# A change to a kernel

A Trainium2 kernel in Tile. Each change is traced through the code before it is run; then its result is given, and at the end why.

## The inputs

From the reference program:

~~~python
D_MODEL = 1024
BATCH = 1
SEQ = 1024
DEPTH = 1
GM_WIDTH = 1024
GM_GROUPS = 8
GM_GROUP_DIM = GM_WIDTH // GM_GROUPS
GM_CHUNK = 128
MLA_HEADS = 16
MLA_NOPE = 64
MLA_ROPE = 32
MLA_V = 64
MLA_Q_LORA = 384
MLA_KV_LORA = 256
ROPE_THETA = 10000.0
Q_BLOCK = 128
MEM_LEN = 256
MEM_HEADS = 4
MEM_HEAD_DIM = D_MODEL // MEM_HEADS
N_GROUPS = 8
EXPERTS_PER_GROUP = 8
N_EXPERTS = N_GROUPS * EXPERTS_PER_GROUP
TOP_K = 2
D_EXPERT = 256
MOE_BLOCK = 128
DEEPNORM_ALPHA = (2 * DEPTH) ** 0.25
DEEPNORM_BETA = (8 * DEPTH) ** -0.25
LN_EPS = 1e-5
RMS_EPS = 1e-6
MAX_POS_OFFSET = 2048
IN_SPLITS = (
    GM_WIDTH,
    2 * GM_WIDTH,
    2 * GM_WIDTH + MLA_Q_LORA,
    2 * GM_WIDTH + MLA_Q_LORA + MLA_KV_LORA,
    2 * GM_WIDTH + MLA_Q_LORA + MLA_KV_LORA + MLA_ROPE,
    2 * GM_WIDTH + MLA_Q_LORA + MLA_KV_LORA + MLA_ROPE + D_MODEL,
)
IN_COLS = IN_SPLITS[-1] + D_MODEL
kernel_name = "hybrid_gmlp_mla_memxattn_hmoe_deepnorm"
_first_inputs = setup_inputs
~~~

The reference program's inputs, by name, type and shape:

~~~text
x: float32 [1, 1024, 1024]
mem: float32 [1, 256, 1024]
positions: int32 [1, 1024]
w_in: float32 [1, 1024, 4768]
b_in: float32 [1, 4768]
gm_ln_g: float32 [1, 1024]
gm_ln_b: float32 [1, 1024]
gm_w_s: float32 [1, 8, 128, 128]
gm_b_s: float32 [1, 8, 128]
w_gm_out: float32 [1, 1024, 1024]
mla_q_norm_g: float32 [1, 384]
mla_kv_norm_g: float32 [1, 256]
w_uq: float32 [1, 384, 1536]
w_uk: float32 [1, 256, 1024]
w_uv: float32 [1, 256, 1024]
w_mla_out: float32 [1, 1024, 1024]
w_o: float32 [1, 1024, 1024]
ln1_g: float32 [1, 1024]
ln1_b: float32 [1, 1024]
w_mq: float32 [1, 1024, 1024]
w_mk: float32 [1, 1024, 1024]
w_mv: float32 [1, 1024, 1024]
w_mo: float32 [1, 1024, 1024]
ln2_g: float32 [1, 1024]
ln2_b: float32 [1, 1024]
w_group_router: float32 [1, 1024, 8]
b_group_router: float32 [1, 8]
w_expert_router: float32 [1, 1024, 64]
b_expert_router: float32 [1, 64]
w_exp_gate: float32 [1, 64, 1024, 256]
w_exp_up: float32 [1, 64, 1024, 256]
w_exp_down: float32 [1, 64, 256, 1024]
ln3_g: float32 [1, 1024]
ln3_b: float32 [1, 1024]
~~~

## The kernel

This version passes the check below. Parts that the changes do not touch are left out, as marked.

~~~python
import math
import contextlib
from contextlib import ExitStack
import numpy as np
import concourse.bacc as _bacc
import concourse.bass as bass
import concourse.tile as tile
from concourse import mybir
from concourse.bass_utils import run_bass_kernel_spmd
from concourse.masks import make_identity
F32 = mybir.dt.float32
FR = mybir.dt.float32r
I32 = mybir.dt.int32
# ... lines 14 to 16 left out
AX = mybir.AxisListType
PSUM = bass.MemoryType.PSUM
DRAM = bass.MemoryType.DRAM
# ... lines 20 to 24 left out
NP = NE // 2
# ... lines 26 to 37 left out
class Act:
    def __init__(self, pool, name, n=8, quad=False):
        pools = pool if isinstance(pool, list) else [pool]
        self.t = [pools[j % len(pools)].tile([128, 2048], FR, name=f"{name}{j}", tag="act") for j in range(n)]
# ... lines 42 to 54 left out
class K:
# ... lines 56 to 65 left out
    def pool(self, name, bufs=1, space=None, side=None):
# ... lines 67 to 85 left out
    def load_w(self, src, n, split=True):
# ... lines 87 to 89 left out
        w = self.wp.tile([128, 2, 1024], FR, name="wsp", tag="wsp")
        self.split(w[:, 0, :n], w[:, 1, :n], raw[:, :n])
        return w
    def mm3(self, out, ah, al, bh, bl, start, stop):
        mm = self.nc.tensor.matmul
        mm(out, ah, bh, start=start, stop=False)
        mm(out, ah, bl, start=False, stop=False)
        mm(out, al, bh, start=False, stop=stop)
# ... lines 98 to 137 left out
    def router_consts(self):
        nc, p = self.nc, self.cp
        ts = nc.vector.tensor_scalar
# ... lines 141 to 144 left out
        self.i8 = iota(8, "i8", -8)
# ... lines 146 to 152 left out
        self.up = p.tile([128, 128], FR, name="up")
        ts(self.up, jp, 0.0, None, op0=ALU.is_gt)
        self.ends = p.tile([NP, NP], FR, name="ends")
        ts(self.ends, jp[:NP, :NP], 0.0, None, op0=ALU.is_ge)
        self.ones = p.tile([128, 128], FR, name="ones")
        ts(self.ones, jp, 0.0, 1.0, op0=ALU.mult, op1=ALU.add)
# ... lines 159 to 162 left out
    def natural(self, ps, t, x, w, kts=range(8), nk=8):
# ... lines 164 to 169 left out
    def latents(self, xT, fill):
        nc = self.nc
        with ExitStack() as px:
# ... lines 173 to 229 left out
            def kr_extra(pt, sl):
# ... lines 231 to 237 left out
                self.split(kr[:64, 0].bitcast(FR), kr[:64, 1], t1)
# ... lines 239 to 288 left out
    def rope_tables(self):
        nc = self.nc
        pos_i = self.gp.tile([128, 1024], F32, name="pos_i", tag="g").bitcast(I32)
# ... lines 292 to 308 left out
    def proj_t(self, pss, w, nk, x):
        mm = self.nc.tensor.matmul
        hs = slice(0, 512), slice(512, 1024)
        for kt in range(nk):
            wh, wl = w(kt)
            st, sp = kt == 0, kt == nk - 1
            for h, ps in zip(hs, pss):
                mm(ps, wh, x.at(0, kt, h), start=st, stop=False)
            for h, ps in zip(hs, pss):
                mm(ps, wh, x.at(1, kt, h), start=False, stop=False)
            for h, ps in zip(hs, pss):
                mm(ps, wl, x.at(0, kt, h), start=False, stop=sp)
    def mla_proj(self, filler):
        nc = self.nc
        with ExitStack() as px:
# ... lines 324 to 329 left out
            def stage(pp):
                st = sp.tile([128, 2, 1024], FR, name="st", tag="st")
# ... lines 332 to 341 left out
            for j in range(4):
# ... lines 343 to 351 left out
                st = sp.tile([128, 2, 1024], FR, name="st", tag="st")
# ... lines 353 to 361 left out
            for g in range(2):
                w = self.load_w(self.i["w_vv"][g], 1024)
                for t in range(8):
# ... lines 365 to 368 left out
                    self.split(vt[:, :, 64:128].bitcast(FR), vt[:, :, 0:64], p3)
# ... lines 370 to 375 left out
    def mla_pools(self, px):
# ... lines 377 to 383 left out
        self.mk = mk = one.tile([128, 256], F32, name="mk")
        nc.gpsimd.memset(mk, 0.0)
        nc.gpsimd.affine_select(out=mk, in_=mk, pattern=[[1, 256]], compare_op=ALU.is_ge, fill=-BIG,
                                base=-128, channel_multiplier=-1)
        self.kts, self.vts, self.qts = [], [], []
        for b in range(3):
            kt = one.tile([97, 2, 1024], FR, name=f"kT{b}")
# ... lines 391 to 393 left out
            vt = one.tile([128, 8, 129], FR, name=f"vT{b}")
            nc.gpsimd.memset(vt[:, :, 128:129].bitcast(F32), 1.0)
            self.vts.append(vt)
            self.qts.append(one.tile([97, 2, 1024], FR, name=f"qT{b}"))
    def mla(self):
# ... lines 399 to 401 left out
        with ExitStack() as px:
            mtile = self.bank
            sm = self.mla_sm
            H = {}
# ... lines 406 to 417 left out
            def maxima(h, qb):
# ... lines 419 to 428 left out
                if c0:
                    nc.vector.tensor_reduce(out=pm[:, qb, 2:3], in_=p0, op=ALU.max, axis=AX.X)
# ... lines 431 to 434 left out
                if d:
                    nc.vector.tensor_reduce(out=pm[:, qb, 1:2], in_=p1[:, :d], op=ALU.max, axis=AX.X)
                if qb == 7:
                    mx = H[h]["mx"] = sm.tile([128, 8], F32, name="mx")
                    nc.vector.tensor_reduce(out=mx, in_=pm, op=ALU.max, axis=AX.X)
            def max_row(h):
# ... lines 441 to 443 left out
                mr = sm.tile([8, 128], FR, name="mr")
# ... lines 445 to 449 left out
            def scores(h, kb):
# ... lines 451 to 461 left out
                nc.vector.tensor_tensor(s[:, q0:q0 + dg], s[:, q0:q0 + dg], self.mk[:, 256 - dg:], op=ALU.add)
                e = ep.tile([128, 1024], F32, name="pe", tag="e")
                nc.scalar.activation(e[:, q0:], s[:, q0:], AF.Exp, scale=MLA_SCALE)
                pq = pp.tile([128, 2, 1024], FR, name="pq", tag="p")
                nc.scalar.activation(pq[:, 0, q0:], e[:, q0:], AF.Copy)
                H[h, kb] = (e, pq)
            def low(h, kb):
# ... lines 469 to 472 left out
            def values(h, kb):
                vt, pq = H[h]["v"], H.pop((h, kb))[1]
                if kb == 0:
                    H[h]["o"] = ps_o.tile([128, 1024], F32, name="po")
                    H[h]["ot"] = op.tile([65, 1024], F32, name="ot")
                po, ot = H[h]["o"], H[h]["ot"]
                for a, b in chunks(kb)[1]:
                    nc.tensor.matmul(po[0:65, a:b], vt[:, kb, 64:129], pq[:, 0, a:b], start=kb == 0, stop=False)
                    nc.tensor.matmul(po[0:64, a:b], vt[:, kb, 0:64], pq[:, 0, a:b], start=False, stop=False)
                    nc.tensor.matmul(po[0:65, a:b], vt[:, kb, 64:129], pq[:, 1, a:b], start=False,
                                     stop=kb == (3 if a < 512 else 4))
                if kb == 3:
                    nc.scalar.activation(ot[:, :512], po[:65, :512], AF.Copy)
                if kb == 4:
                    nc.scalar.activation(ot[:, 512:], po[:65, 512:], AF.Copy)
# ... lines 488 to 507 left out
            with tc.manual_schedule(engines={ET.PE, ET.Activation, ET.DVE, ET.Pool}):
                for i in range(-AHEAD, N):
# ... lines 510 to 513 left out
                    def put_low(at):
                        if lows == at and 0 <= i + 1 < N:
                            h, n = divmod(i + 1, 8)
                            low(h, KO[n])
# ... lines 518 to 547 left out
    def mem_kv(self, between):
        nc = self.nc
        mt = [self.pb.tile([128, 2048], FR, name=f"memT{j}", tag="act").rearrange("p (k n) -> p k n", k=8) for j in range(2)]
        for k in range(2):
            self.split(mt[0][:, 4 * k:4 * k + 4], mt[1][:, 4 * k:4 * k + 4], self.memr[:, k])
        for f in range(8):
# ... lines 554 to 558 left out
            self.split(st[:, 0].bitcast(FR), st[:, 1], ps[:, :256])
# ... lines 560 to 562 left out
        for sl in range(2):
            wts = [self.load_w(self.i["w_mv"][sl, kk], 1024) for kk in range(4)]
            for m in range(2):
# ... lines 566 to 570 left out
                self.split(st[:, 0].bitcast(FR), st[:, 1], ps)
                self.unit()
                self.defer(1, lambda m=m, sl=sl, st=st: nc.sync.dma_start(self.mv_d[m, :, :, sl * 512:(sl + 1) * 512], st))
    def gmlp(self, half):
        nc = self.nc
        one, sm = self.g1, self.gsm
        if half == 0:
# ... lines 578 to 582 left out
            self.wsT = one.tile([128, 2, 1024], FR, name="wsT")
# ... lines 584 to 593 left out
        vs = self.g1.tile([128, 2, 4, 1024], FR, name="vs", tag="vs")
# ... lines 595 to 628 left out
    def load_a(self, aT):
        for f in range(8):
            a = self.gp.tile([128, 1024], F32, name="al", tag="g")
# ... lines 632 to 676 left out
    def out_ln(self, aT, wname, res, gname, bname, dst, xT, loads=lambda: None):
        nc = self.nc
        with ExitStack() as px:
# ... lines 680 to 686 left out
            for sl in range(2):
# ... lines 688 to 692 left out
                for t in range(8):
                    ts = slice(t * 128, (t + 1) * 128)
# ... lines 695 to 715 left out
                    def turn(t=t, ts=ts, x=x):
                        nc.sync.dma_start(dst[t], x)
                        for q in range(2):
# ... lines 719 to 723 left out
                            self.last = self.split(xT.four(0, q, ts), xT.four(1, q, ts), p3)
                    self.defer(2, turn)
    def clear_y(self, pool):
# ... lines 727 to 729 left out
        for f in range(8):
            self.nc.sync.dma_start(y[f], z[:, None, :].to_broadcast([128, 8, 256]))
            yield
    def mem_attn(self, xT, qT, oT):
# ... lines 734 to 749 left out
        with ExitStack() as px:
# ... lines 751 to 753 left out
            def scores(h, half):
                if half == 0:
                    mk = kvp.tile([128, 2, 2, 256], FR, name="mk", tag="mk")
                    for f in range(2):
                        nc.sync.dma_start(mk[:, f].bitcast(F32), self.mk_d[2 * h + f])
                    mv = self.wp.tile([128, 2, 1024], FR, name="mv", tag="wsp")[:, 0].rearrange("p (m a n) -> p m a n", m=2, a=2)
                    for m in range(2):
                        nc.sync.dma_start(mv[:, m].bitcast(F32), self.mv_d[m][:, :, h * 256:(h + 1) * 256])
                    kv[h] = mk, mv
                mk, mv = kv[h]
                e4 = self.gp.tile([128, 1024], F32, name="e4", tag="g").rearrange("p (c n) -> p c n", c=4)
                for c2 in range(2):
                    ps = self.bank().rearrange("p (c n) -> p c n", c=2)
                    for c in range(2):
                        t = 4 * half + 2 * c2 + c
                        ts = slice(t * 128, (t + 1) * 128)
                        for f in range(2):
                            self.mm3(ps[:, c], qT.at(0, 2 * h + f, ts), qT.at(1, 2 * h + f, ts), mk[:, f, 0], mk[:, f, 1],
                                     f == 0, f == 1)
                    nm = sm.tile([128, 2], F32, name="nm")
                    nc.vector.tensor_reduce(out=nm, in_=ps, op=ALU.max, axis=AX.X)
# ... lines 775 to 784 left out
            def turn(e4):
                pT = self.wp.tile([128, 2, 1024], FR, name="pT", tag="wsp").rearrange("p m (a n) -> p m a n", a=2)
                for m in range(2):
                    pt = self.bank()
                    for c in range(4):
                        nc.tensor.transpose(pt[:, c * 128:(c + 1) * 128], e4[:, c, m * 128:(m + 1) * 128], self.ident)
                    self.split(pT[:, m, 0], pT[:, m, 1], pt)
                return pT
            def values(h, half, pT):
                mv = kv[h][1]
                for d in range(2):
                    po = self.bank()
                    dsl = slice(d * 128, (d + 1) * 128)
                    for m in range(2):
                        self.mm3(po, mv[:, m, 0, dsl], mv[:, m, 1, dsl], pT[:, m, 0], pT[:, m, 1], m == 0, m == 1)
                    hs = slice(half * 512, (half + 1) * 512)
                    self.split(oT.at(0, 2 * h + d, hs), oT.at(1, 2 * h + d, hs), po)
            E, P = {}, {}
            clear = self.clear_y(kvp)
            for i in range(10):
                if i < 8:
                    E[i] = scores(*divmod(i, 2))
                    next(clear)
                if i >= 2:
                    values(*divmod(i - 2, 2), P.pop(i - 2))
                if 1 <= i < 9:
                    P[i - 1] = turn(E.pop(i - 1))
    def logits_load(self):
        self.wr = self.load_w(self.i["w_r"], 576)
    def logits(self, x2T, t0, n):
        nc, wr = self.nc, self.wr
        ps = self.bank()
        m = n * 128
        hs = slice(t0 * 128, t0 * 128 + m)
        for kt in range(8):
            ks = slice(kt * 72, (kt + 1) * 72)
            self.mm3(ps[:72, :m], wr[:, 0, ks], wr[:, 1, ks], x2T.at(0, kt, hs), x2T.at(1, kt, hs), kt == 0, kt == 7)
        self.unit()
        lt = self.gp.tile([128, 1024], F32, name="lt", tag="g")
        self.last = nc.scalar.activation(lt[:72, :m], ps[:72, :m], AF.Identity, bias=self.rb)
        yield
        pl = self.bank()[:, :72 * n].rearrange("p (c n) -> p c n", c=n)
        for c in range(n):
            nc.tensor.transpose(pl[:, c], lt[:72, c * 128:(c + 1) * 128], self.ident[:72, :72])
        nc.vector.tensor_copy(self.L[:, t0:t0 + n], pl)
    def router_tiles(self, px):
# ... lines 831 to 846 stand in the diff
        stt, g, mm = nc.vector.scalar_tensor_tensor, nc.gpsimd, nc.tensor.matmul
        hs = slice(t0, t0 + nt)
        L = self.L[:, hs]
        n = [0]
        def t4(*d):
            n[0] += 1
            return p.tile([128, nt, *d], F32, name=f"rh{t0}_{n[0]}")
        def bc(c, d):
            return c[:, :, None].to_broadcast([128, nt, d])
        b8 = self.i8[:, None, :].to_broadcast([128, nt, 8])
        def first_max(v, j):
            m, at, c = self.mx[:, j, hs], t4(), t4(8)
            tr(out=m, in_=v, op=ALU.max, axis=AX.X)
            yield
            if nt > 2:
                tt(c, v, bc(m, 8), op=ALU.is_ge)
                yield
                tt(c, c, b8, op=ALU.mult)
            else:
                for t in range(nt):
                    stt(c[:, t], v[:, t], m[:, t:t + 1], self.i8, op0=ALU.is_ge, op1=ALU.mult)
            yield
            tr(out=at, in_=c, op=ALU.min, axis=AX.X)
            return at
        ga = yield from first_max(L[:, :, 0:8], 0)
        yield
        hi, gb, ipg = t4(), t4(), t4(NP)
        g.tensor_scalar(hi, ga, -4.0, None, op0=ALU.is_ge)
        g.tensor_scalar(ipg[:, :, 0], hi, float(NP), None, op0=ALU.mult)
        g.tensor_scalar(gb, ga, -8.0, None, op0=ALU.mult)
        g.tensor_tensor(gb, gb, ipg[:, :, 0], op=ALU.add)
        g.tensor_tensor(ipg, self.ip[:, None, :].to_broadcast([128, nt, NP]), bc(gb, NP), op=ALU.add)
        g.tensor_scalar(self.side[:, hs], hi, -2.0, 1.0, op0=ALU.mult, op1=ALU.add)
        pe = self.pe[:, hs]
        if nt > 2:
            o = t4(8)
            tt(o, b8, bc(ga, 8), op=ALU.is_equal)
            yield
            tt(pe.rearrange("p t (g j) -> p t g j", g=8), L[:, :, 8:72].rearrange("p t (g j) -> p t g j", g=8),
               o[:, :, :, None].to_broadcast([128, nt, 8, 8]), op=ALU.mult)
        else:
            for t in range(nt):
                stt(pe[:, t], self.g8, ga[:, t:t + 1], L[:, t, 8:72], op0=ALU.is_equal, op1=ALU.mult)
        yield
        es = t4(8)
        tr(out=es, in_=pe.rearrange("p t (g j) -> p t j g", g=8), op=ALU.add, axis=AX.X)
        yield
        for k in range(2):
            at = yield from first_max(es, 1 + k)
            yield
            if k == 0:
                o = t4(8)
                tt(o, b8, bc(at, 8), op=ALU.is_equal)
                yield
                stt(es, o, -BIG, es, op0=ALU.mult, op1=ALU.add)
            tt(self.oh[:, k, hs], ipg, bc(at, NP), op=ALU.is_equal)
            if k == 0:
                pp = self.bank_g()[:, :nt * NP].rearrange("p (t e) -> p t e", t=nt)
                for t in range(t0):
                    mm(pp, self.ones, self.M[:, t][:, None, :].to_broadcast([128, nt, NP]), start=t == 0, stop=False)
            yield
            g.tensor_tensor(self.V0[:, k, hs], self.oh[:, k, hs], bc(self.idv[:, 8 * k + t0:8 * k + t0 + nt], NP), op=ALU.mult)
        tt(self.M[:, hs], self.oh[:, 0, hs], self.oh[:, 1, hs], op=ALU.add)
        yield
        mm(pp, self.up, self.M[:, hs], start=t0 == 0, stop=False)
        for t in range(nt - 1):
            mm(pp[:, t + 1:], self.ones, self.M[:, t0 + t][:, None, :].to_broadcast([128, nt - 1 - t, NP]), start=False,
               stop=t == nt - 2)
        for k in range(2):
            tt(self.tmp[:, k, hs], self.oh[:, k, hs], pp, op=ALU.mult)
        yield
        for k in range(2):
            tr(out=self.rk[:, k, hs], in_=self.tmp[:, k, hs], op=ALU.add, axis=AX.X)
        yield
        for t in range(t0, t0 + nt, 2):
            for k in range(2):
                self.rank_onehot(k, t)
                for u in range(2):
                    mm(self.pv, self.R[k][t // 2][:, u], self.V0[:, k, t + u], start=k + t + u == 0, stop=k + t + u == 8)
                yield
# ... lines 927 to 934 stand in the diff
        ts(g, ps, -1024.0, -1024.0, op0=ALU.is_ge, op1=ALU.mult)
        self.indexed = self.nc.vector.scalar_tensor_tensor(gi, ps, 2048.0, g, op0=ALU.add, op1=ALU.add)
# ... lines 937 to 944 stand in the diff
    def router_weights(self, t0, nt):
        nc, p = self.nc, self.rp
        tt, stt = nc.vector.tensor_tensor, nc.vector.scalar_tensor_tensor
        hs = slice(t0, t0 + nt)
        gd, gs, ex = (p.tile([128, nt, n], F32, name=f"{c}{t0}") for c, n in (("gd", 8), ("gs", 1), ("ex", 1)))
        gs, ex = gs[:, :, 0], ex[:, :, 0]
        tt(gd, self.L[:, hs, 0:8], self.mx[:, 0, hs, None].to_broadcast([128, nt, 8]), op=ALU.subtract)
        tt(ex, self.mx[:, 2, hs], self.mx[:, 1, hs], op=ALU.subtract)
        nc.scalar.activation(gd, gd, AF.Exp)
        nc.scalar.activation(ex, ex, AF.Exp)
        yield
        nc.vector.tensor_reduce(out=gs, in_=gd, op=ALU.add, axis=AX.X)
        yield
        stt(gs, ex, 1.0, gs, op0=ALU.add, op1=ALU.mult)
        yield
        nc.vector.reciprocal(gs, gs)
        yield
        w = self.w
        tt(w[:, 0, hs], gs, self.side[:, hs], op=ALU.mult)
        yield
        tt(w[:, 1, hs], w[:, 0, hs], ex, op=ALU.mult)
        for k in range(2):
            tt(self.wt[:, k, hs], self.oh[:, k, hs], w[:, k, hs, None].to_broadcast([128, nt, NP]), op=ALU.mult)
        yield
        for k in range(2):
            self.split(self.W[k][:, hs, 0], self.W[k][:, hs, 1], self.wt[:, k, hs])
    def warm(self, n):
        R = self.R[0][0].rearrange("p t n -> p (t n)")
        p = self.eps_y.tile([128, 1024], F32, name="py", tag="py")
        for j in range(n):
            self.nc.tensor.matmul(p[:, :256], self.ones, R, start=True, stop=True)
    def router_masks(self):
        pw = self.bank_o()[:, :2 * NP]
        for n in range(16):
            if n == 8:
                yield
            t, k = divmod(n, 2)
            self.nc.tensor.matmul(pw, self.R[k][t // 2][:, t % 2], self.W[k][:, t].rearrange("p a n -> p (a n)"), start=n == 0, stop=n == 15)
# ... lines 983 to 1014 stand in the diff
        fl, sl, jj, ge = (p.tile([128, 2, 8], F32, name=n) for n in ("fl", "sl", "jj", "ge"))
        g.tensor_scalar(fl, self.rk, 128.0, None, op0=ALU.is_ge)
        for m in range(2, 8):
            g.tensor_scalar(ge, self.rk, 128.0 * m, None, op0=ALU.is_ge)
# ... lines 1019 to 1066 stand in the diff
        R = self.ep.tile([128, 2, 1024], FR, name="R", tag="ex", bufs=1).rearrange("p k (j t n) -> p k j t n", j=4, t=2)
        self.R = [[R[:, k, j] for j in range(4)] for k in range(2)]
        self.W = [self.ep.tile([128, 2, 256], FR, name=f"W{k}", tag="ehs").rearrange("p a n -> p (a n)").rearrange("p (t a n) -> p t a n", t=8, a=2)
                  for k in range(2)]
        one = px.enter_context(self.pool("exg"))
        self.xg = [one.tile([128, 1024], F32, name=f"xg{b}") for b in range(3)]
        self.ey = [one.tile([128, 1024], F32, name="ey")]
    def more_rows(self):
        big = self.rx.tile([128, 2048], FR, name="xys", tag="act").bitcast(F32)
        self.nc.gpsimd.memset(big[:, :1024], 0.0)
        self.xg.append(big[:, :1024])
        self.ey.append(big[:, 1024:])
    def expert_psum(self, px):
        self.eps_x = px.enter_context(self.pool("epx", 1, PSUM))
        self.eps_g = px.enter_context(self.pool("epg", 2, PSUM))
        self.eps_h = px.enter_context(self.pool("eph", 1, PSUM))
        self.eps_y = px.enter_context(self.pool("epy", 1, PSUM))
        self.eps_o = px.enter_context(self.pool("epo", 1, PSUM))
    def wload(self, src, pool):
        raw = pool.tile([128, 2048], FR, name="raw", tag="act").bitcast(F32)
        if len(src.shape) == 3:
            self.nc.sync.dma_start(raw.rearrange("p (k n) -> p k n", k=2), src)
        else:
            for c in self.halves(len(self.raws)):
                d = self.nc.sync.dma_start(raw[:, c], src[:, c])
        if self.behind is not None:
            self.tc.add_manual_dep(d.ins, self.behind.ins.name, mybir.DependencyInfo(mybir.DependencyClass.Sync, mybir.DependencyReason.DATA), reason="behind smaller transfers")
        return raw
    def gather(self, n, idx):
        xg = self.xg[n % 4]
        self.nc.gpsimd.indirect_dma_start(out=xg, out_offset=None, in_=self.x2_d.rearrange("t p d -> (t p) d"),
                                          in_offset=bass.IndirectOffsetOnAxis(ap=idx, axis=0),
                                          bounds_check=1023, oob_is_err=False)
        return xg
    def scatter(self, n, y, idx):
        s = self.nc.gpsimd.indirect_dma_start(out=self.y_d, out_offset=bass.IndirectOffsetOnAxis(ap=idx, axis=0),
                                          in_=y, in_offset=None, bounds_check=2047, oob_is_err=False)
        if 0 < n < NP - 1:
            self.tc.declare_no_dep(s.ins, self.scattered.ins, reason="rows of another pair")
        self.scattered = s
    def turn_x(self, xg, n=1):
        px = self.eps_x.tile([128, 1024], F32, name="px", tag="px")
        x = self.ep.tile([128, 2, 1024], FR, name="ex", tag="ex", bufs=1)
        for f in range(8):
            self.nc.tensor.transpose(px[:, f * 128:(f + 1) * 128], xg[:, f * 128:(f + 1) * 128], self.ident)
# ... lines 1112 to 1115 left out
    def gate_up(self, pg, x, w, c):
        for k in range(4):
            sl = slice(k * 512, (k + 1) * 512)
            xs = slice((4 * c + k) * 128, (4 * c + k + 1) * 128)
            self.mm3(pg, x[:, 0, xs], x[:, 1, xs], w[0][:, sl], w[1][:, sl], 4 * c + k == 0, 4 * c + k == 7)
    def bank_g(self):
        return self.eps_g.tile([128, 512], F32, name="pg", tag="pg")
    def bank_o(self):
        return self.eps_o.tile([128, 512], F32, name="pov", tag="pov")
    def hidden(self, pg, mask):
        nc = self.nc
        h = self.ep.tile([128, 256], F32, name="eh", tag="eh")
        nc.scalar.activation(h, pg[:, :256], AF.Silu)
        nc.vector.scalar_tensor_tensor(h, pg[:, 256:], mask, h, op0=ALU.mult, op1=ALU.mult)
        return h
    def turn_h(self, h):
# ... lines 1132 to 1134 left out
        hs = self.ep.tile([128, 2, 256], FR, name="ehs", tag="ehs")
# ... lines 1136 to 1144 left out
    def pair(self, n, xs, w, mask, sidx, xg, al, ahead, between=lambda: None, first=lambda: None):
        nc = self.nc
        h = []
        for b in range(2):
            pg = self.bank_g()
            for c in range(2):
# ... lines 1151 to 1157 left out
                self.gate_up(pg, xs, w(2 * b + c), c)
            h.append(self.hidden(pg, mask[:, b]))
# ... lines 1160 to 1165 left out
        py = self.eps_y.tile([128, 1024], F32, name="py", tag="py")
# ... lines 1167 to 1173 left out
        def store():
            y = self.ey[(n + 1) % 2] if n < NP else xg
            for c in (slice(0, 1024),) if n != NP - 1 else (slice(0, 512), slice(512, 1024)):
                nc.vector.scalar_tensor_tensor(y[:, c], xg[:, c], al, py[:, c], op0=ALU.mult, op1=ALU.add)
# ... lines 1178 to 1189 left out
        self.slots, self.holds = 7 * [self.pb], {}
# ... lines 1191 to 1197 left out
    def high(self, n):
        if n < min(len(self.src), 6 * NP):
            w = [self.pa[0].tile([128, 2048], FR, name="wh", tag="act")]
            for c in self.halves(n):
                self.nc.scalar.activation(w[0][:, c], self.raws[n][:, c], AF.Copy)
            self.ws[n] = w
    def low(self, n, eng, load=True):
        if n < min(len(self.src), 6 * NP):
            w = self.ws[n]
            w.append(self.pa[1].tile([128, 2048], FR, name="wl", tag="act"))
            for c in self.halves(n):
                eng.tensor_tensor(w[1][:, c], self.raws[n][:, c], w[0][:, c].bitcast(F32), op=ALU.subtract)
            if load:
                self.load(self.room(n))
    def room(self, n):
        return n + 12 - (n >= 7)
    def gathers(self):
        gi = self.main[0]
        return {i: self.gather(i, gi[:, i:i + 1]) for i in range(3)}
    def experts(self, rest, xg):
        nc, tc = self.nc, self.tc
        gi, si, al = self.main
        xs = {}
        xs[0] = self.turn_x(xg[0], 2)
        mask = self.main_mask
        ready = 0
        order = contextlib.ExitStack()
        ET = mybir.EngineType
        order.enter_context(tc.manual_schedule(engines={ET.PE, ET.Activation, ET.DVE, ET.Pool}))
        for i in range(NP):
            def ahead():
                nonlocal ready
                slow = lambda m: m % 6 == 5 and m < 6 * NP - 6
                m = ready + 2
                self.high(m + 1)
                if slow(m + 1):
                    self.low(m + 1, nc.gpsimd, False)
                if ready and not slow(m):
                    self.low(m, nc.vector)
                elif ready:
                    self.load(self.room(m))
                ready += 1
            def between():
                if i + 1 < NP:
                    xs[i + 1] = self.turn_x(xg[i + 1])
            def first():
                if 1 <= i and i + 3 < NP:
                    xg[i + 3] = self.gather(i + 3, gi[:, i + 3:i + 4])
# ... lines 1246 to 1252 stand in the diff
                next(over, None)
            if i == 20:
                rest.close()
                lgb = self.final_loads(self.ctx)
# ... lines 1257 to 1263 stand in the diff
                self.flush()
                self.post()
                self.src += [self.y_d.rearrange("(k t p) d -> t p k d", k=2, t=8)[t] for t in range(8)]
                self.load(self.room(ready + 1))
            self.pair(i, xs.pop(i), lambda c: self.ws[6 * i + c], mask[:, :, i:i + 1],
                      si[:, i:i + 1] if i < NP - 1 else None, xg[i], al[:, i:i + 1], ahead, between, first)
        self.flush()
        self.post()
        self.final()
        order.close()
        tc.no_sync_barrier()
        with tc.If(self.nb > 0):
            self.overflow()
    def select(self, idx):
        g = self.nc.gpsimd
        f = self.fin.tile([128, 1], F32, name="tok", bufs=1)
        self.sel = self.fin.tile([128, 1024], FR, name="sel", bufs=1)
        g.tensor_copy(f, idx)
        for t in range(8):
            g.tensor_scalar(self.sel[:, t * 128:(t + 1) * 128], self.i128, f, -128.0 * t, op0=ALU.subtract, op1=ALU.is_equal)
            yield
# ... lines 1285 to 1300 stand in the diff
                nc.vector.tensor_copy(oa, al[:, bass.ds(j, 1)])
                one = lambda a: a.rearrange("o p n -> (o p) n") if len(a.shape) == 3 else a.rearrange("o p c n -> (o p) c n")
                src = self.wparts(*(one(q[bass.ds(e + d, 1)]) for q in (gu, wd) for d in (0, NP)))
                self.src, self.raws, self.ws = src, [self.wload(q, self.pb) for q in src], {}
                xg = self.gather(0, og)
                x = self.turn_x(xg)
                n = iter(range(6))
                def ahead():
                    c = next(n, None)
                    if c is not None:
                        self.high(c)
                        self.low(c, nc.vector)
                ahead()
                self.pair(NP, x, lambda c: self.ws[c], om, os_, xg, oa, ahead)
                self.flush()
                self.post()
        self.scatter(NP - 1, self.ey[0], self.main[1][:, NP - 1:])
        self.final(False)
    def final_loads(self, px):
        nc = self.nc
        self.lgb = px.enter_context(self.pool("lgb", side="right")).tile([128, 2, 1024], F32, name="lgb")
        self.fin = px.enter_context(self.pool("fins", 8, side="right"))
        one = self.fin.tile([1, 128], F32, name="one", bufs=1)
        nc.gpsimd.memset(one, 1.0)
        for j, n in enumerate(("ln3_g", "ln3_b")):
            row = self.fin.tile([1, 1024], F32, name="row", bufs=1)
            nc.sync.dma_start(row, self.i[n])
            yield
            for q in range(2):
                c = slice(q * 512, (q + 1) * 512)
                pg = self.bank_g()
                nc.tensor.matmul(pg, one, row[:, c], start=True, stop=True)
                nc.scalar.activation(self.lgb[:, j, c], pg, AF.Copy)
    def final(self, first=True):
        nc, mm = self.nc, self.nc.tensor.matmul
        stt = nc.vector.scalar_tensor_tensor
        lg, lb = self.lgb[:, 0], self.lgb[:, 1]
        sm = self.fin
        halves = [slice(q * 512, (q + 1) * 512) for q in range(2)]
        nc.scalar.activation(sm.tile([128, 1], F32, name="fs"), self.i128[:, :1], AF.Sqrt)
        if first:
            y2 = self.ep.tile([128, 2, 1024], FR, name="ex", tag="ex", bufs=1)
            yl = self.ey[0]
            for c in halves:
                self.split(y2[:, 0, c], y2[:, 1, c], yl[:, c])
        def row_sum(t):
            if first:
                y = self.raws[6 * NP + t].rearrange("p (k n) -> p k n", k=2)
            else:
                y = self.pa[t % 2].tile([128, 2048], FR, name="fy", tag="act").bitcast(F32).rearrange("p (k n) -> p k n", k=2)
# ... lines 1351 to 1354 left out
            if first:
                for c in halves:
                    mm(ps[:, c], self.ident, y[:, 1, c], start=True, stop=False)
                    for j in range(2):
                        mm(ps[:, c], self.sel[:, t * 128:(t + 1) * 128], y2[:, j, c], start=False, stop=j == 1)
# ... lines 1360 to 1386 left out
def build(nc, tc, ctx, ins, out, upto=99):
# ... lines 1388 to 1412 left out
    with ExitStack() as dense:
# ... lines 1414 to 1444 left out
                        k.proj_in_t(xT, 9)
                        k.proj_in_t(xT, 10)
                        for j in range(4):
                            st(2 * j)
                            k.proj_in_t(xT, 11 + j)
                            st(2 * j + 1)
                        k.proj_in_t(xT, 15)
                        st = k.gmlp(1)
                        k.proj_in_t(xT, 16)
                        k.proj_in_t(xT, 17)
                        for j in range(4):
                            st(2 * j)
                            k.proj_in_t(xT, 18 + j)
                            st(2 * j + 1)
                        k.proj_in_t(xT, 22)
                        k.flush()
                    w = k.load_w(k.i["w_t"][23], 1024)
                    aT = Act(front.enter_context(k.pool("aT", 8, side="right")), "aT")
                    k.load_a(aT)
                    k.proj_in_t(xT, 23, w)
                    k.flush()
                k.mem_load(late)
                k.mla_pools(mla)
                heads = k.mla()
                k.gate_gm(aT, heads)
                k.flush()
                front.close()
                next(heads, None)
                mla.close()
                if upto < 3:
                    return k
                k.psp = dense.enter_context(k.pool("psd2", 8, PSUM))
                k.pb = ctx.enter_context(k.pool("bigB", 8, side="right"))
                k.mem_kv(k.load_o)
        k.pa = [ctx.enter_context(k.pool(f"bigA{j}", 4, side="right")) for j in range(2)]
        mg = Act(k.pa, "mg")
        k.merge(k.oT, mg)
        x1T = Act(k.pb, "x1T", quad=True)
        k.out_ln(mg, "w_o", k.i["x"], "ln1_g", "ln1_b", k.x1_d, x1T)
        qT = Act(k.pa, "qT")
        o2 = Act(k.pb, "o2", quad=True)
        k.mem_attn(x1T, qT, o2)
        x2T = Act(k.pa, "x2T", quad=True)
        k.out_ln(o2, "w_mo", k.x1_d, "ln2_g", "ln2_b", k.x2_d, x2T, k.logits_load)
# ... lines 1489 to 1496 stand in the diff
        lg = [k.logits(x2T, *q) for q in ((0, 4), (4, 2), (6, 2))]
        next(lg[0])
        k.flush()
        k.holds = {n: k.normed for n in range(8)}
        k.load(7)
        if 4 == 4: next(lg[0], None)
        next(lg[1])
        if 4 == 6: next(lg[0], None)
        next(lg[1], None)
        next(lg[2])
        parts = [k.router_part(0, 4), k.router_part(4, 8 - 4)]
        for _ in range(9):
            next(parts[0])
        next(lg[2], None)
    k.expert_pools(ctx)
    k.expert_psum(ctx)
    ring = 8 * [k.pb] + 2 * [k.rx]
    k.slots = ring[:7] + [k.pa[1]] + ring[7:] + 20 * ring
    k.load(HOLD)
    k.pv = k.eps_h.tile([128, 256], F32, name="ph", tag="ph")[:, :NP]
    wts = [k.router_weights(0, 4), k.router_weights(4, 8 - 4)]
    n = 0
    while parts:
        n += 1
        for q in list(parts):
            if next(q, 0) == 0:
                parts.remove(q)
        if len(parts) == 1 and 1:
            next(wts[0], None)
        if n == 4:
            for t in k.xg:
# ... lines 1528 to 1534 stand in the diff
        for q in list(wts):
            if next(q, 0) == 0:
                wts.remove(q)
    m = k.router_masks()
    next(m)
    k.warm(6)
    next(m, None)
    k.warm(16)
    k.high(2)
    for n in range(2):
        k.low(n, nc.vector)
    k.low(2, nc.gpsimd)
    order.close()
    k.experts(rest, xg)
    return k
def layout(a):
    c = np.ascontiguousarray
    w_in = np.asarray(a["w_in"])[0]
    b_in = np.asarray(a["b_in"])[0]
    x = np.asarray(a["x"])[0]
    def g(n):
        return np.asarray(a[n])[0]
    def nat(w, per, n):
        kt = w.shape[0] // 128
        v = w.reshape(kt, 128, -1)
        gr = [v[i:i + per] for i in range(0, kt, per)]
        res = np.zeros((len(gr), 128, per * v.shape[2]), w.dtype)
        for j, q in enumerate(gr):
            res[j, :, :q.shape[0] * v.shape[2]] = q.transpose(1, 0, 2).reshape(128, -1)
        return c(res)
    def nat2(w):
        return np.stack([nat(w[:, :512], 2, 512), nat(w[:, 512:], 2, 512)])
    def tr(w):
        kt, f = w.shape[0] // 128, w.shape[1] // 128
        return c(w.reshape(kt, 128, f, 128).transpose(2, 1, 0, 3).reshape(f, 128, kt * 128))
    kr = np.arange(2688, 2720)
    kvc = np.concatenate([np.arange(2432, 2688), kr[:16], kr[:16], kr[16:], kr[16:]])
    tcols = np.concatenate([np.arange(0, 1024), np.arange(2720, 4768)])
    w_v = w_in[:, 1024:2048]
    inv = np.float32(10000.0) ** (-(np.arange(16, dtype=np.float32)) / np.float32(16))
    rope_c = np.stack([np.tile(inv, 8), np.repeat(np.float32([-1.0, 1.0]), 64)], 1).astype(np.float32)
    w_uq = g("w_uq")
    hd = np.arange(16)[:, None] * 96
    qn = (hd + np.arange(64)).reshape(-1)
    qr = (hd.reshape(4, 1, 4, 1) + 64 + np.arange(2)[None, :, None, None] * 16 + np.arange(16)).reshape(-1)
# ... lines 1580 to 1619 left out
def program(arrays, upto=99):
    nc = _bacc.Bacc("TRN2", target_bir_lowering=False, num_devices=1)
    dts = {"float32": F32, "int32": I32}
# ... lines 1623 to 1632 left out
~~~

## The check

Each version is built for the chip and then run in the instruction-level simulator with its race detector on. The run must end, and the outputs must be finite and agree with the reference within bounds. A version can fail by a data race, a semaphore race, a deadlock, NaN or inf, wrong values, a read of memory that it has not written, or a refusal by the build. The simulator fills memory that was never written with NaN and refuses most reads of bytes that still belong to an earlier tile. Tile gives a tile its slot at its first write; tiles of one tag take their slots in the order in which the code first writes them, while other ready work may be reordered; a deadlock over slots is found when the kernel is built. The race detector takes semaphore waits and drains, with what follows from them, as order. Queue order serves between TensorE's matmuls and transposes, except in the row-tile case below; on another engine it does not order a compute instruction's write after an earlier compute instruction's read, whatever the distance. It also counts as data races, when nothing orders them, two engines on one PSUM bank and 32-partition quadrant, reads included; two matmuls from different row tiles of one tiling mode into one bank and quadrant; and two Pool instructions in which different Q7 cores both read or both write the same 16 partitions, the cores being counted from each operand's start partition. A wait on an engine's compute instruction covers its earlier compute instructions. Most reads of SBUF or PSUM bytes last written under another tensor's name are refused, padding included.

## Change 1, to the kernel above

~~~diff
--- before.py
+++ after.py
@@ -831,16 +831,15 @@
         nc, p = self.nc, px.enter_context(self.pool("rout", side="right"))
         self.rp = p
         self.side = p.tile([128, 8], F32, name="side")
-        self.oh = p.tile([128, 2, 8, NP], F32, name="oh")
+        self.oh = self.rt.tile([128, 2, 8, NP], F32, name="oh")
         self.V0 = p.tile([128, 2, 8, NP], FR, name="V")
         self.M = p.tile([128, 8, NP], FR, name="M")
         self.pe = p.tile([128, 8, 64], F32, name="pe")
         self.tmp = p.tile([128, 2, 8, NP], F32, name="tmp")
-        self.Ro = [p.tile([128, 2, 128], FR, name=f"Ro{j}") for j in range(2)]
-        self.w = p.tile([128, 2, 8], F32, name="w")
+        self.w = self.rt.tile([128, 2, 8], F32, name="w")
         self.wt = p.tile([128, 2, 8, NP], F32, name="wt")
         self.mx = p.tile([128, 3, 8], F32, name="mx3")
-        self.rk = p.tile([128, 2, 8], F32, name="rk")
+        self.rk = self.rt.tile([128, 2, 8], F32, name="rk")
     def router_part(self, t0, nt):
         nc, p = self.nc, self.rp
         tt, ts, tr = nc.vector.tensor_tensor, nc.vector.tensor_scalar, nc.vector.tensor_reduce
@@ -927,8 +926,8 @@
     def rank_onehot(self, k, t):
         self.nc.vector.tensor_tensor(self.R[k][t // 2], self.i128[:, None, :].to_broadcast([128, 2, 128]),
                                      self.rk[:, k, t:t + 2, None].to_broadcast([128, 2, 128]), op=ALU.is_equal)
-    def indices(self, ps, n, name):
-        p, rt, ts = self.rp, self.rt, self.nc.vector.tensor_scalar
+    def indices(self, p, rt, ps, n, name):
+        ts = self.nc.vector.tensor_scalar
         g = p.tile([128, n], F32, name=name + "g")
         gi, si = (rt.tile([128, n], I32, name=name + c) for c in ("gi", "si"))
         al = rt.tile([128, n], F32, name=name + "al")
@@ -937,8 +936,8 @@
         ts(si, ps, 2048.0, None, op0=ALU.add)
         ts(al, ps, -1024.0, ALPHA, op0=ALU.is_lt, op1=ALU.mult)
         return gi, si, al
-    def masks(self, pw, n, name):
-        mk = self.rt.tile([128, 2, n], F32, name=name + "m")
+    def masks(self, rt, pw, n, name):
+        mk = rt.tile([128, 2, n], F32, name=name + "m")
         self.nc.vector.tensor_scalar(mk[:, 0], pw, 0.0, None, op0=ALU.max)
         self.nc.vector.tensor_scalar(mk[:, 1], pw, -1.0, 0.0, op0=ALU.mult, op1=ALU.max)
         return mk
@@ -983,32 +982,36 @@
         pws = self.rp.tile([128, 2, NP], F32, name="pws")
         self.nc.vector.tensor_copy(pws, pw.rearrange("p (a n) -> p a n", a=2))
         self.nc.vector.tensor_tensor(pws[:, 0], pws[:, 0], pws[:, 1], op=ALU.add)
-        self.main_mask = self.masks(pws[:, 0], NP, "x")
-    def router_overflow(self):
-        nc, p = self.nc, self.rp
-        v, g = nc.vector, nc.gpsimd
-        mm = nc.tensor.matmul
+        self.main_mask = self.masks(self.rt, pws[:, 0], NP, "x")
+    def router_counts(self):
+        nc, p = self.nc, self.rt
+        v, mm = nc.vector, nc.tensor.matmul
         pc = self.bank_o()[:, :128]
         for t in range(8):
             mm(pc[:NP], self.M[:, t], self.ones, start=t == 0, stop=t == 7)
-        cn, ob, nb = (p.tile([NP, 1], F32, name=n) for n in ("cn", "ob", "nb"))
-        yield
-        v.tensor_copy(cn, pc[:NP, 0:1])
-        g.tensor_scalar(ob, cn, 128.0, None, op0=ALU.is_gt)
-        for m in range(2, 8):
-            g.tensor_scalar(nb, cn, 128.0 * m, None, op0=ALU.is_gt)
-            g.tensor_tensor(ob, ob, nb, op=ALU.add)
-        R = self.Ro
-        obb = R[0][:NP, 0]
-        self.V = self.V0.rearrange("p k t n -> p (k t n)")[:, :192].rearrange("p (a b n) -> p a b n", a=4, b=3)
-        g.tensor_copy(obb, ob.to_broadcast([NP, 128]))
+        cn, ob = (p.tile([NP, 1], F32, name=n) for n in ("cn", "ob"))
+        past = p.tile([NP, 8], F32, name="past")
+        yield
+        v.tensor_scalar(cn, pc[:NP, 0:1], -1024.0, None, op0=ALU.add)
+        v.tensor_scalar(past, self.i8[:NP], 128.0, cn, op0=ALU.mult, op1=ALU.is_lt)
+        v.tensor_reduce(out=ob, in_=past, op=ALU.add, axis=AX.X)
+        obb = p.tile([NP, 128], FR, name="obb")
+        v.tensor_scalar(ob, ob, -1.0, 0.0, op0=ALU.add, op1=ALU.max)
+        v.tensor_copy(obb, ob.to_broadcast([NP, 128]))
         yield
         po = self.bank_o()[:, :2 * NP].rearrange("p (a n) -> p a n", a=2)
         mm(po[:, 0], obb, self.up[:NP, :NP], start=True, stop=True)
         mm(po[:, 1], obb, self.ends, start=True, stop=True)
         yield
-        ose = p.tile([128, 2, NP], F32, name="ose")
-        v.tensor_copy(ose, po)
+        self.ose = p.tile([128, 2, NP], F32, name="ose")
+        v.tensor_copy(self.ose, po)
+        self.nbi = p.tile([128, 1], I32, name="nbi")
+        v.tensor_copy(self.nbi, self.ose[:, 1, NP - 1:NP])
+    def router_overflow(self, p):
+        nc = self.nc
+        v, g = nc.vector, nc.gpsimd
+        mm = nc.tensor.matmul
+        ose = self.ose
         pv2 = p.tile([128, 32], F32, name="pv2")
         W2 = p.tile([128, 2, 2, 8], FR, name="W2")
         self.split(W2[:, 0], W2[:, 1], self.w, g)
@@ -1019,48 +1022,48 @@
             g.tensor_tensor(fl, fl, ge, op=ALU.add)
         g.tensor_scalar(ge, fl, -128.0, None, op0=ALU.mult)
         g.tensor_tensor(sl, ge, self.rk, op=ALU.add)
+        big = self.pa[1].tile([128, 2048], FR, name="ovs", tag="act")
+        tmp = big[:, :512].bitcast(F32).rearrange("p (k t n) -> p k t n", k=2, t=8)
         for k in range(2):
-            g.tensor_tensor(self.tmp[:, k], self.oh[:, k], ose[:, 0][:, None, :].to_broadcast([128, 8, NP]), op=ALU.mult)
-        yield
+            g.tensor_tensor(tmp[:, k], self.oh[:, k], ose[:, 0][:, None, :].to_broadcast([128, 8, NP]), op=ALU.mult)
         for k in range(2):
-            v.tensor_reduce(out=jj[:, k], in_=self.tmp[:, k], op=ALU.add, axis=AX.X)
+            v.tensor_reduce(out=jj[:, k], in_=tmp[:, k], op=ALU.add, axis=AX.X)
         g.tensor_tensor(jj, jj, fl, op=ALU.add)
         g.tensor_scalar(fl, fl, 1.0, None, op0=ALU.min)
         g.tensor_tensor(jj, jj, fl, op=ALU.mult)
         g.tensor_scalar(jj, jj, -1.0, None, op0=ALU.add)
+        R = [big[:, 512 + 256 * j:768 + 256 * j].rearrange("p (u n) -> p u n", u=2) for j in range(2)]
+        V4 = big[:, 1024:1216].rearrange("p (a b n) -> p a b n", a=4, b=3)
         for n in range(16):
             k, t = divmod(n, 8)
             g.tensor_scalar(R[n % 4 // 2][:, n % 2], self.i128, sl[:, k, t:t + 1], None, op0=ALU.is_equal)
-            V = self.V[:, n % 4]
+            V = V4[:, n % 4]
             g.tensor_scalar(V[:, 0], self.i16, jj[:, k, t:t + 1], self.idv[:, n:n + 1], op0=ALU.is_equal, op1=ALU.mult)
             for j in range(2):
                 g.tensor_scalar(V[:, 1 + j], self.i16, jj[:, k, t:t + 1], W2[:, j, k, t:t + 1].bitcast(F32),
                                 op0=ALU.is_equal, op1=ALU.mult)
             if n % 4 == 3:
-                yield
                 pg = self.bank_o()[:, :32]
                 for j in range(4):
-                    mm(pg[:, :16], R[j // 2][:, j % 2], self.V[:, j, 0], start=j == 0, stop=j == 3)
+                    mm(pg[:, :16], R[j // 2][:, j % 2], V4[:, j, 0], start=j == 0, stop=j == 3)
                 pw = pg[:, 16:]
                 for j in range(8):
-                    mm(pw, R[j // 4][:, j // 2 % 2], self.V[:, j // 2, 1 + j % 2], start=j == 0, stop=j == 7)
-                yield
+                    mm(pw, R[j // 4][:, j // 2 % 2], V4[:, j // 2, 1 + j % 2], start=j == 0, stop=j == 7)
                 if n == 3:
                     v.tensor_copy(pv2, pg)
                 else:
                     v.tensor_tensor(pv2, pv2, pg, op=ALU.add)
-        yield
-        self.over = self.indices(pv2[:, :16], 16, "o")
-        self.over_mask = self.masks(pv2[:, 16:], 16, "o")
-        eb = self.pe.rearrange("p t n -> p (t n)").rearrange("p (b e) -> p b e", b=16)
+        over = self.indices(p, p, pv2[:, :16], 16, "o")
+        mask = self.masks(p, pv2[:, 16:], 16, "o")
+        eb = big[:, 1536:].bitcast(F32).rearrange("p (b e) -> p b e", b=16)
         v.tensor_tensor(eb, ose[:, 1][:, None, :].to_broadcast([128, 16, NP]),
                         self.i16[:, :, None].to_broadcast([128, 16, NP]), op=ALU.is_le)
-        ebf = p.tile([128, 17], F32, name="ebf")
-        v.tensor_reduce(out=ebf[:, 0:16], in_=eb, op=ALU.add, axis=AX.X)
-        g.tensor_scalar(ebf[:, 0:16], ebf[:, 0:16], NP - 1.0, None, op0=ALU.min)
-        g.tensor_copy(ebf[:, 16:17], ose[:, 1, NP - 1:NP])
-        self.obi = self.rt.tile([128, 17], I32, name="obi")
-        g.tensor_copy(self.obi, ebf)
+        ebf = p.tile([128, 16], F32, name="ebf")
+        v.tensor_reduce(out=ebf, in_=eb, op=ALU.add, axis=AX.X)
+        g.tensor_scalar(ebf, ebf, NP - 1.0, None, op0=ALU.min)
+        obi = p.tile([128, 16], I32, name="obi")
+        g.tensor_copy(obi, ebf)
+        return over, mask, obi
     def expert_pools(self, px):
         self.rx = px.enter_context(self.pool("rawx", 3))
         self.ep = px.enter_context(self.pool("ex", 2))
@@ -1246,7 +1249,7 @@
                 if i > 20:
                     next(sel, None)
             if i == 1:
-                over = self.router_overflow()
+                over = self.router_counts()
                 self.more_rows()
                 xg[3] = self.gather(3, gi[:, 3:4])
             if i >= 1:
@@ -1257,7 +1260,7 @@
                 next(lgb)
                 sel = self.select(gi[:, NP - 1:])
             if i == 24:
-                self.nb = nc.values_load(self.obi[0:1, 16:17], min_val=0, max_val=15)
+                self.nb = nc.values_load(self.nbi[0:1, 0:1], min_val=0, max_val=15)
             if i in (22, 24):
                 next(lgb, None)
             if i == NP - 1:
@@ -1285,16 +1288,15 @@
     def overflow(self):
         nc, tc = self.nc, self.tc
         gu, wd = self.i["w_gu"], self.i["w_dn"]
-        gi, si, al = self.over
-        mask = self.over_mask
         with ExitStack() as po:
             ix = po.enter_context(self.pool("ovi"))
+            (gi, si, al), mask, obi = self.router_overflow(ix)
             og = ix.tile([128, 1], I32, name="og")
             os_ = ix.tile([128, 1], I32, name="os")
             om = ix.tile([128, 2, 1], F32, name="om")
             oa = ix.tile([128, 1], F32, name="oa")
             with tc.For_i(0, self.nb, 1) as j:
-                e = nc.values_load(self.obi[0:1, bass.ds(j, 1)], min_val=0, max_val=NP - 1)
+                e = nc.values_load(obi[0:1, bass.ds(j, 1)], min_val=0, max_val=NP - 1)
                 nc.vector.tensor_copy(og, gi[:, bass.ds(j, 1)])
                 nc.vector.tensor_copy(os_, si[:, bass.ds(j, 1)])
                 nc.vector.tensor_copy(om, mask[:, :, bass.ds(j, 1)])
@@ -1489,8 +1491,8 @@
         k.weights.close()
         k.first_weights()
         k.rt = ctx.enter_context(k.pool("rt", side="right"))
-        k.L = k.rt.tile([128, 8, 72], F32, name="L")
         k.router_tiles(rest)
+        k.L = k.rp.tile([128, 8, 72], F32, name="L")
         order = contextlib.ExitStack()
         ET = mybir.EngineType
         order.enter_context(tc.manual_schedule(engines={ET.PE, ET.Activation, ET.DVE, ET.Pool}))
@@ -1528,7 +1530,7 @@
                 nc.gpsimd.memset(t, 0.0)
             for j in range(2):
                 k.high(j)
-    k.main = k.indices(k.pv, NP, "x")
+    k.main = k.indices(k.rp, k.rt, k.pv, NP, "x")
     k.holds = {HOLD: k.indexed}
     xg = k.gathers()
     while wts:
~~~

### Trace

1. The diff in order.
   - `router_tiles`: `oh`, `w` and `rk` move from `rp` to `rt`; `Ro` goes.
   - `indices` and `masks` take their pools as arguments.
   - `router_counts` computes `cn`, `past`, `ob`, `obb`, `ose` and `nbi` in `rt`, with PSUM tag `pov`.
   - `router_overflow(p)` is no longer a generator. Its scratch is `big` (`ovs`, tag `act`, pool `pa[1]`), and its small tiles come from `p`.
   - In `experts`, the generator started at i == 1 is now `router_counts`, and `nb` loads `nbi`.
   - `overflow` calls `router_overflow(ix)` inside the If.
   - `L` moves to `rp`; the main `indices` call names both pools.

2. Are the new counts right? `i8` is `iota(8, "i8", -8)`, so it runs from -8 to -1. `cn` is count - 1024. `past` tests i8*128 < cn: at -8 it asks count > 0, at -7 count > 128, at -4 count > 512, at -1 count > 896. The sum less 1, floored at 0, counts m = 1..7 with count > 128m. The old code began with count > 128 and added m = 2..7. A count of 0 gives max(-1, 0) = 0, and a count of 300 gives 3 - 1 = 2 both ways. The arithmetic agrees.

3. Are the operands of that block legal? `pc[:NP, 0:1]` is a VectorE read of PSUM. `past` is [32, 8] with pointer scalar `cn` [32, 1], starting on the same partition 0. `obb` is [32, 128] FR, and `self.up[:NP, :NP]` has the same 32 contraction rows. `po` is [128, 2, 32] F32, 256 bytes of one bank. The second `start=True` clears the bank's written-bits, but the first product was already finished by `stop=True`, and the Trainium skill (PSUM) says bits are cleared and data is kept. Both halves survive.

4. When does the generator run, and is `nbi` written before its load? Three yields make four segments, advanced at i = 1, 2, 3 and 4. The `nbi` copy falls in the fourth, and `values_load(self.nbi[0:1, 0:1]...)` comes at i == 24. `self.M` is in `rp`, which `rest.close()` ends at i == 20; its last read is in the segment at i = 1. Closed by those indices.

5. What does the If read after `rest` is closed? `self.w`, `self.rk` and `self.oh` are in `rt`, entered on `ctx`. `ose` is `self.rt.tile(...)`. `L`, `mx`, `pe`, `tmp` and `V0` remain in `rp`, and no line of the new `router_overflow` names them. The definitions of `i16`, `i128` and `idv` are left out; the printed neighbours in `router_consts` come from `self.cp`, and `i128` is already read after i == 20 by `select`. `L` is first written by `logits` only after `router_tiles` has set `rp`.

6. Do the parts of `big` overlap? `tmp` is columns 0..511, 2*8*32 = 512. R[0] is 512..767 and R[1] is 768..1023. V4 is 1024..1215, 4*3*16 = 192. `eb` is 1536..2047, 16*32 = 512. They are disjoint, and each is written before it is read under the name `ovs`. For n = 0..3 the group fills R[0][0], R[0][1], R[1][0], R[1][1] and V4 0..3; n = 4 overwrites R[0][0] after the matmuls that read it, an edge that the tile tracking supplies; n = 15 ends the fourth group. The slot in `pa[1]` is released after the `eb` reduction, before the loop's `wl` tiles need it.

7. Which tiles now share the pool `ovi`? `self.pool("ovi")` uses the default `bufs=1`. With no explicit tag, the name serves as the tag: `self.xg = [one.tile([128, 1024], F32, name=f"xg{b}") ...]` needs three live slots from a `bufs=1` pool and gets them only by different names.
   - `router_overflow(ix)` takes pv2, W2, fl, sl, jj, ge and ebf.
   - `self.indices(p, p, ..., "o")` takes `name + "g"` = "og", then "ogi", "osi" and "oal".
   - `self.masks(p, pv2[:, 16:], 16, "o")` takes `name + "m"` = "om".
   - `obi` has no explicit name and gets its own variable name or the one given, "obi".
   - `overflow` then takes `name="og"`, "os", "om" and "oa" from the same `ix`.

   Two names meet: "og" and "om".

8. Does "og" block? The first "og" is the F32 scratch `g`, last read by the `scalar_tensor_tensor` that forms `gi`. The second `og` is first written by `nc.vector.tensor_copy(og, gi[:, bass.ds(j, 1)])`, which follows. The scratch can be released before that write, and the slot is sized to the larger tile, 64 bytes. This pair closes.

9. Does "om" block? The first is `mk` [128, 2, 16], returned as `mask`. The second is `om` [128, 2, 1], whose first write is `nc.vector.tensor_copy(om, mask[:, :, bass.ds(j, 1)])`. Tag "om" has one slot. `mask` is released only after its last accessor, and that accessor is this very copy. The copy needs a slot for `om` before it can issue. So the copy waits for the release of `mask`, and the release waits for the copy. Each loop trip reads `mask` at another j, so no earlier release exists.

10. Was this cycle there before? The old `masks` did `self.rt.tile(..., name=name + "m")`, so the mask sat in pool `rt` under "om", while the small `om` sat in `ovi`. Two pools meant two slots. Passing `ix` into `masks` joins them. Does a run with nb = 0 avoid it? The slots of the If body are allocated when the kernel is built, whatever nb is at run time, so the input does not matter.

11. The counts, the `big` layout, the moved tiles and the pool lifetimes show no fault. The shared single slot "om" is a cycle on every schedule and is met during the build's slot allocation, before simulation. The forecast is a deadlock over slots in pool `ovi`.

Verdict before the run: it deadlocks (chance of passing: 4 in 100).

### Result

The version deadlocked.

~~~text
DeadlockException: Deadlock detected!
Tile om_17082 (needed by I-17112, InstTensorCopy from kernel.py::1302) is waiting for a slot of tag 'om' (without tag= or offset=, a tile's tag is its name) of pool 'ovi' (bufs=1); all of that tag's slots are held by om_17071.
If the tiles on a line above must be live at the same time, raise bufs= for their tag or give some of them another tag.
  line 1632, in kernel: nc, _ = program(arrays)
  line 1627, in program: with tile.TileContext(nc, schedule_with_timeline_sim=True) as tc, ExitStack() as ctx:
~~~

## Trying a fix

Step 9 found it: `om_17082`, first written by copy I-17112 at line 1302, waits for tag `om` of `ovi` (bufs=1), held by `om_17071`, the mask that copy reads. A repair must give the mask its own tag. The prefix `"o"` also merges both `og` tiles.

~~~diff
--- before.py
+++ after.py
@@ -1054,6 +1054,6 @@
                 else:
                     v.tensor_tensor(pv2, pv2, pg, op=ALU.add)
-        over = self.indices(p, p, pv2[:, :16], 16, "o")
-        mask = self.masks(p, pv2[:, 16:], 16, "o")
+        over = self.indices(p, p, pv2[:, :16], 16, "ov")
+        mask = self.masks(p, pv2[:, 16:], 16, "ov")
         eb = big[:, 1536:].bitcast(F32).rearrange("p (b e) -> p b e", b=16)
         v.tensor_tensor(eb, ose[:, 1][:, None, :].to_broadcast([128, 16, NP]),
~~~

The names become `ovg`, `ovgi`, `ovsi`, `oval` and `ovm`, none of them used by another tile of `ovi`, so `om` and `og` in the loop have slots of their own. The two added slots hold at most 128 bytes per partition each. The remaining risk is a fault behind the deadlock, in the `ovs` slot of `pa[1]` or in the left-out constants; the trace's checks make that less likely. Chance of passing: 83 in 100.

The patched version was refused by the build.

~~~text
DOES NOT COMPILE: [INTERNAL_ERROR] [NCC_INLA001] Unhandled exception with message: === BIR verification failed ===
Reason: Instruction output is consumed by FP32r matmult I-16960 but is not rounded to FP32r
Instruction: I-17074
Opcode: TensorTensor
Instruction Source: (TensorTensor: I-17074)Source Kernel "program:"File "kernel.py",line 1059
Output index: 0
Argument AP:
Access Pattern: [[2048,128],[1,512]]
Offset: 1536
Memory Location: {ovs_16934}@SB<0,122848>(128x8192)#Internal DebugInfo: <ovs_16934||[128, 2048]>
~~~

### A second try, on top of the first

The first try's cause held: the slot deadlock is gone, and a fault that it hid now shows. I-17074, the TensorTensor of line 1059, writes `eb` at offset 1536 of `ovs_16934`, 512 columns. `big` is FR and the matmuls read `R` and `V4` from it as FR, I-16960 among them, but `eb` is written through `.bitcast(F32)`, so without rounding. The matmuls read only columns 512 to 1215, so the refusal likely goes by memory location and not by columns. Change 1 put the F32 scratch into `big`; before, it lay in `self.pe` and `self.tmp`. `tmp`, columns 0 to 511, has the same slip. Both must be written as FR and only read as F32. Separate F32 tiles would also do.

~~~diff
--- before.py
+++ after.py
@@ -1024,9 +1024,9 @@
         g.tensor_tensor(sl, ge, self.rk, op=ALU.add)
         big = self.pa[1].tile([128, 2048], FR, name="ovs", tag="act")
-        tmp = big[:, :512].bitcast(F32).rearrange("p (k t n) -> p k t n", k=2, t=8)
+        tmp = big[:, :512].rearrange("p (k t n) -> p k t n", k=2, t=8)
         for k in range(2):
             g.tensor_tensor(tmp[:, k], self.oh[:, k], ose[:, 0][:, None, :].to_broadcast([128, 8, NP]), op=ALU.mult)
         for k in range(2):
-            v.tensor_reduce(out=jj[:, k], in_=tmp[:, k], op=ALU.add, axis=AX.X)
+            v.tensor_reduce(out=jj[:, k], in_=tmp[:, k].bitcast(F32), op=ALU.add, axis=AX.X)
         g.tensor_tensor(jj, jj, fl, op=ALU.add)
         g.tensor_scalar(fl, fl, 1.0, None, op0=ALU.min)
@@ -1056,9 +1056,9 @@
         over = self.indices(p, p, pv2[:, :16], 16, "ov")
         mask = self.masks(p, pv2[:, 16:], 16, "ov")
-        eb = big[:, 1536:].bitcast(F32).rearrange("p (b e) -> p b e", b=16)
+        eb = big[:, 1536:].rearrange("p (b e) -> p b e", b=16)
         v.tensor_tensor(eb, ose[:, 1][:, None, :].to_broadcast([128, 16, NP]),
                         self.i16[:, :, None].to_broadcast([128, 16, NP]), op=ALU.is_le)
         ebf = p.tile([128, 16], F32, name="ebf")
-        v.tensor_reduce(out=ebf, in_=eb, op=ALU.add, axis=AX.X)
+        v.tensor_reduce(out=ebf, in_=eb.bitcast(F32), op=ALU.add, axis=AX.X)
         g.tensor_scalar(ebf, ebf, NP - 1.0, None, op0=ALU.min)
         obi = p.tile([128, 16], I32, name="obi")
~~~

Every write into `ovs` is now FR, as the writes to `V0` on Pool and to `R` on VectorE already are. Rounding should lose nothing: `eb` holds 0 or 1, and `tmp` holds block counts, at most 15. Layout, slot size and order stay the same. The risk left is a further fault that only simulation shows, in the If body or in the earlier release of `rest`. Chance of passing: 84 in 100.

The patched version passed the check.

The run confirms that the new names and the FR writes together satisfy the build and the simulator's check; the patched version was not run on a chip. The patch cures both faults, with no wait or work removed, and gives up only the mask's and scratch's sharing of slots with the loop's tiles. The message named `eb` alone, so the `tmp` hunk, and the claim that the check goes by memory location, are not proven by themselves. The printed matmuls read neither the columns of `eb` nor those of `tmp`, so the FR writes meet the build's rule and mend no operand that a matmul reads. The first try says that a repair must give the mask its own tag; the deadlock message also allows more `bufs=` for the tag.

## Why change 1 failed

The message of the failing version gives the rule: without `tag=` or `offset=` a tile's tag is its name, and with `bufs=1` two live tiles of that name cannot coexist. Before the change the mask came from `self.rt.tile(...)`, so the same two names lay in different pools and never competed.

The second refusal gives its own rule: an instruction's output that an FP32r matmul is held to consume must be rounded to FP32r. Before the change, the F32 scratch lay in the F32 tiles `self.pe` and `self.tmp`, which shared no tile with a matmul operand.

On a chip. The build stops while the instructions are being ordered, so no program exists and nothing reaches a chip.

On a chip. The second refusal stops the build too, at BIR verification, so nothing reaches a chip. The build stops while the instructions are being ordered, so no program exists and nothing reaches a chip.

The trace in hindsight. Step 9 decided the first fault, resting on the names gathered in step 7 and the change of pool noted in step 10. Two slips: step 7 says "obi has no explicit name", but the line is `obi = p.tile([128, 16], I32, name="obi")`; and step 5 says that `L` remains in `rp`, while this change moves it there from `rt`, as step 1 says. Nothing depended on either.

The trace missed the second fault. Step 6 checked the columns of `big` and the order of its uses, but not the dtype of the writes that go through `.bitcast(F32)`. Step 11 then found no fault in the layout; its forecast of the first message still held.

Step 8 let the "og" pair pass, and the first message names only "om". That fits but does not prove it, since the patched version renames both. Step 5 rested partly on left-out definitions of `i16` and `idv`. The patched version keeps the column layout of `big`, the new counts and the pool lifetimes, and it passed with them; whether the inputs of the check entered the If body is not shown.

To carry over. When a helper that builds tile names from a prefix is handed a different pool, expand every name it makes and compare it with the other names in that pool. With `bufs=1`, check that the last use of the earlier tile can come before the first write of the next tile of the same tag; a first write that itself reads the earlier tile rules this out. When scratch moves into a tile that also feeds FP32r matmuls, check the dtype of every write into that tile, even where the columns are disjoint.
